# A change to a kernel

A Trainium2 kernel in Tile. Each change is traced through the code before it is run; then its result is given, and at the end why.

## The inputs

From the reference program:

~~~python
D_MODEL = 2048
BATCH = 1
SEQ = 256
DEPTH = 1
DEC_BATCH = 8
DEC_SEQ = 4
PAST_LEN = 256
PAGE_SIZE = 128
D_RNN = D_MODEL // 2
RNN_BLOCKS = 8
RNN_BLK = D_RNN // RNN_BLOCKS
RNN_CONV = 4
LRU_C = 8.0
HEAD_DIM = 128
D_ATT = D_MODEL // 2
N_HEADS = D_ATT // HEAD_DIM
N_KV = 2
HPG = N_HEADS // N_KV
KV_W = 2 * N_KV * HEAD_DIM
CMP_BLOCK = 32
CMP_STRIDE = 16
SLC_BLOCK = 64
TOPK = 8
WINDOW = 512
WIN_Q_BLOCK = 128
D_FF = 3 * D_MODEL
FFN_CONV = 3
D_IN = 2 * D_RNN + D_ATT + 3 * KV_W + 3 * N_HEADS + 2 * D_MODEL
RMS_EPS = 1e-6
NEG = -1e30
FORCE = 1e9
kernel_name = 'hawk_nsa_convffn_step'
~~~

The reference program's inputs, by name, type and shape:

~~~text
x_prompt: float32 [1, 256, 2048]
x_sample: float32 [8, 4, 2048]
cache_kv_cmp: float32 [1, 20, 128, 2, 2, 128]
cache_kv_slc: float32 [1, 20, 128, 2, 2, 128]
cache_kv_win: float32 [1, 8, 256, 2, 2, 128]
state_rnn_h: float32 [1, 8, 1024]
state_rnn_conv: float32 [1, 8, 3, 1024]
state_ffn_conv: float32 [1, 8, 2, 6144]
page_table: int32 [8, 2]
norm_mix: float32 [1, 2048]
w_in: float32 [1, 2048, 8728]
rnn_conv_w: float32 [1, 4, 1024]
rnn_conv_b: float32 [1, 1024]
rnn_wa: float32 [1, 8, 128, 128]
rnn_ba: float32 [1, 1024]
rnn_wx: float32 [1, 8, 128, 128]
rnn_bx: float32 [1, 1024]
rnn_lambda: float32 [1, 1024]
cmp_w: float32 [1, 2, 32, 128, 128]
cmp_pos: float32 [1, 2, 32, 128]
w_proj_rnn: float32 [1, 1024, 2048]
w_proj_att: float32 [1, 1024, 2048]
w_out: float32 [1, 2048, 2048]
norm_ffn: float32 [1, 2048]
ffn_w_gate: float32 [1, 2048, 6144]
ffn_w_up: float32 [1, 2048, 6144]
ffn_conv_w: float32 [1, 3, 6144]
ffn_conv_b: float32 [1, 6144]
ffn_w_down: float32 [1, 6144, 2048]
norm_final: float32 [2048]
~~~

## The kernel

This version passes the check below. Parts that the changes do not touch are left out, as marked.

~~~python
import math
from contextlib import ExitStack
import numpy as np
import concourse.bass as bass
import concourse.tile as tile
from concourse import mybir
from concourse._compat import with_exitstack
F32 = mybir.dt.float32
F32R = mybir.dt.float32r
BF16 = mybir.dt.bfloat16
I32 = mybir.dt.int32
AF = mybir.ActivationFunctionType
ALU = mybir.AluOpType
AX = mybir.AxisListType
PSUM = bass.MemoryType.PSUM
P = 128
D = 2048
NP = 256
NB = 8
TS = 4
NS = NB * TS
N = NP + NS
KD = D // P
DR = 1024
RB = DR // P
NH = 8
NG = 2
HPG = NH // NG
DFF = 6144
FB = DFF // P
NPOOL = 20
EPS = 1e-6
BIG = 1e30
SC = 1.0 / math.sqrt(P)
RW = 3 + NP + NB * (3 + TS)
RC = RW - 3
FW = 2 + NP + NB * (2 + TS)
FC = FW - 2
RS = 320
SLOPE = [2.0 ** -(h + 1) for h in range(NH)]
V_GM, V_GF, V_GL = 0, 16, 32
V_CW, V_CB, V_BA, V_BX, V_LAM = 48, 80, 88, 96, 104
V_FW, V_FB = 112, 256
V_N = 304
C_ID, C_NDP, C_NDC, C_CM, C_SL = 0, 128, 512, 544, 576
C_NDS, C_NDSC, C_SLR, C_REP, C_MP, C_RM = 584, 872, 1000, 1002, 1130, 1134
C_N = 1142
def constants():
    c = np.zeros((P, C_N), np.float32)
    t = np.arange(P)
    c[:, C_ID:C_ID + P] = np.eye(P)
    for o, t0, n in ((0, 0, 128), (128, 128, 256)):
        d = (t[:, None] + t0) - np.arange(n)[None, :]
        c[:, C_NDP + o:C_NDP + o + n] = np.where(d >= 0, -d, -BIG)
    for tb in range(2):
        n = np.arange(16)
        d = (t[:, None] + tb * 128) - (16 * n + 31)[None, :]
        ok = (d >= 0) & (n < 15)[None, :]
        c[:, C_NDC + 16 * tb:C_NDC + 16 * tb + 16] = np.where(ok, -d, -BIG)
        c[:, C_CM + 16 * tb:C_CM + 16 * tb + 16] = ok
    c[:, C_SL:C_SL + 8] = np.array(SLOPE)[None, :]
    b, p, s = t // 16, (t // 4) % 4, t % 4
    c[:, C_NDS:C_NDS + 256] = -(256 + s[:, None] - np.arange(256)[None, :])
    kb, ks = np.arange(NS) // TS, np.arange(NS) % TS
    ok = (b[:, None] == kb[None, :]) & (ks[None, :] <= s[:, None])
    c[:, C_NDS + 256:C_NDS + 288] = np.where(ok, -(s[:, None] - ks[None, :]), -BIG)
    kb, kn = t // 16, t % 16
    ok = (b[:, None] == kb[None, :]) & (kn < 15)[None, :]
    c[:, C_NDSC:C_NDSC + 128] = np.where(ok, -(256 + s[:, None] - (16 * kn + 31)[None, :]), -BIG)
    for g in range(NG):
        c[:, C_SLR + g] = np.array(SLOPE)[g * HPG + p]
    c[b * TS + s, C_REP + t] = 1.0
    c[t, C_MP + p] = 1.0
    c[t, C_RM + t // 16] = 1.0
    return c
@with_exitstack
def body(ctx, tc, a, o):
    nc = tc.nc
    V, S, G, T = nc.vector, nc.scalar, nc.gpsimd, nc.tensor
    ctx.enter_context(tc.manual_schedule())
    cst = ctx.enter_context(tc.tile_pool(name="cst", bufs=1))
    wt = ctx.enter_context(tc.tile_pool(name="wt", bufs=3))
    hp = ctx.enter_context(tc.tile_pool(name="hp", bufs=1))
    tmp = ctx.enter_context(tc.tile_pool(name="tmp", bufs=2))
    ps = ctx.enter_context(tc.tile_pool(name="ps", bufs=2, space=PSUM))
    def bank(tag, bufs):
        return lambda: ps.tile([P, 512], F32, tag=tag, name="ps_" + tag, bufs=bufs)
    psg, pss, pst, pso, psb = bank("g", 2), bank("s", 2), bank("t", 1), bank("o", 1), bank("b", 2)
    def pool(name, side="left", bufs=1):
        cm = tc.tile_pool(name=name, bufs=bufs, side=side, reuse_waits="tile")
        return cm, cm.__enter__()
    def close(cm):
        cm.__exit__(None, None, None)
    def w_tiles(src, shape=(8, P)):
        raw = wt.tile([P, *shape], F32, tag="raw", name="raw", bufs=4)
        if src is not None:
            nc.sync.dma_start(raw, src)
        return raw
    def w_parts(raw):
        shape = list(raw.shape)
        wh = wt.tile(shape, F32R, tag="wh", name="wh", bufs=3)
        wl = wt.tile(shape, F32R, tag="wl", name="wl", bufs=3)
        return wh, wl
    srcs = [a[w][j, i] for w, js in (("wxr", range(RB)), ("wgr", range(RB)), ("wq", range(NH)), ("wks", range(4)),
                                     ("wkw", range(2))) for j in js for i in range(2)]
    srcs += [a["wcm"][0, lh, k] for lh in range(2) for k in range(2)]
    srcs += [a["wkw"][j, i] for j in (2, 3) for i in range(2)] + [a["wgn"]]
    GN = len(srcs) - 1
    srcs += [a["wcm"][1, lh, k] for lh in range(2) for k in range(2)]
    for w, v in (("wga", "wpr"), ("wgb", "wpa")):
        for j in range(KD):
            srcs += [a[w][j, 0], a[w][j, 1], a[v][j]]
    srcs += [a["wo"][j, i] for j in range(KD) for i in range(2)]
    for hf in range(2):
        for f in range(hf * FB // 2, (hf + 1) * FB // 2):
            srcs += [a["wg"][f, 0], a["wg"][f, 1], a["wu"][f, 0], a["wu"][f, 1]]
        srcs += [a["wd"][hf, j, i] for j in range(KD) for i in range(3)]
    raws, ready, at_ = [], [], [0]
    def load_w():
        i = at_[0]
        at_[0] += 1
        while len(ready) < min(i + 3, len(srcs)):
            while len(raws) < min(len(ready) + 4, len(srcs)):
                src = srcs[len(raws)]
                raws.append(w_tiles(src, src.shape[1:]))
            n = len(ready)
            if n == GN:
                w = wt.tile([P, KD, 64], F32R, tag="wh", name="wg2", bufs=3)
                V.memset(w[:, :, 24:32].bitcast(F32), 0.0)
                ready.append((w[:, :, 0:24], w[:, :, 32:56], w))
            else:
                ready.append(w_parts(raws[n]))
            split(*ready[n][:2], raws[n])
        return ready[i]
    def split(hi, lo, src, eng=V):
        S.activation(hi, src, AF.Copy)
        eng.tensor_sub(lo, src, hi.bitcast(F32))
    def split3(part, src):
        rest = ap.tile([P, 512], F32, tag="rest", name="rest", bufs=2)
        shape = part(0).shape
        r = rest[:, :int(np.prod(shape[1:]))]
        if len(shape) == 3:
            r = r.rearrange("p (a b) -> p a b", b=shape[2])
        elif len(shape) == 4:
            r = r.rearrange("p (a b c) -> p a b c", b=shape[2], c=shape[3])
        S.activation(part(0), src, AF.Copy)
        yield r
        S.activation(part(1), r, AF.Copy)
        V.tensor_sub(part(2), r, part(1))
    def mm3(out, wh, wl, xh, xl, first, last):
        T.matmul(out, wh, xh, start=first, stop=False)
        T.matmul(out, wh, xl, start=False, stop=False)
        T.matmul(out, wl, xh, start=False, stop=last)
    def unit(out, n, xh, xl):
        for i in range(n):
            wh, wl = load_w()
            for k in range(8):
                kk = 8 * i + k
                mm3(out, wh[:, k], wl[:, k], xh[:, kk], xl[:, kk], kk == 0, kk == 8 * n - 1)
            if i < n - 1:
                yield
    late = []
    def run(gens, side=None):
        n = 0
        for g in gens:
            old, late[:] = late[:], []
            for _ in g:
                for f in old:
                    f()
                old, late[:] = late[:], []
                for f in (side or {}).get(n, ()):
                    f()
                n += 1
            late[:] = old + late
    vec = cst.tile([P, V_N], F32, name="vec")
    cs = cst.tile([P, C_N], F32, name="cs")
    ones = cst.tile([P, P], F32, name="ones")
    V.memset(ones, 1.0)
    mhalf = cst.tile([P, 4], F32, name="mhalf")
    V.memset(mhalf, -0.5)
    warm = tmp.tile([P, 4], F32, tag="rt", name="warm", bufs=1)
    ident = cs[:, C_ID:C_ID + P]
    def vcol(c, j):
        return vec[:, c + j:c + j + 1]
    def rows(pool, k, name, off, tag=None):
        t = pool.tile([P, k, RS], F32R, tag=tag or name, name=name)
        return t[:, :, off:off + N]
    hh = rows(hp, KD, "hh", 0)
    gap = hp.tile([P, 48], F32, tag="gap", name="gap")
    hl = rows(hp, KD, "hl", 8)
    def norm_in(x, gcol, hi, lo):
        S.activation(hi, x, AF.Copy, scale=gcol)
        V.scalar_tensor_tensor(lo, x, gcol, hi.bitcast(F32), op0=ALU.mult, op1=ALU.subtract)
    def squares(acc, x, first):
        if first:
            G.tensor_mul(acc[:, :N], x, x)
        else:
            sq = tmp.tile([P, N], F32, tag="sx", name="sq", bufs=2)
            G.tensor_mul(sq, x, x)
            G.tensor_add(acc[:, :N], acc[:, :N], sq)
    def new_acc():
        acc = tmp.tile([P, 384], F32, tag="cv", name="acc")
        V.memset(acc[:, N:], 0.0)
        return acc
    def rms_sum(q, acc, first, last):
        for tb in range(3):
            T.matmul(q[:, tb:tb + 1], acc[:, tb * P:(tb + 1) * P], ones[:, 0:1], start=first and tb == 0, stop=last,
                     skip_group_check=True)
    def rms_root(q):
        ms = tmp.tile([P, 4], F32, tag="ms", name="ms", bufs=1)
        V.tensor_scalar(ms[:, :3], q[:, :3], 1.0 / D, EPS, op0=ALU.mult, op1=ALU.add)
        rt = tmp.tile([P, 4], F32, tag="rt", name="rt", bufs=1)
        G.tensor_tensor(rt[:, :3], ms[:, :3], mhalf[:, :3], op=ALU.pow)
        return rt
    def rms_bcast(rt):
        q = pss()
        for tb in range(3):
            n = min(P, N - tb * P)
            T.matmul(q[:, tb * P:tb * P + n], rt[:, tb:tb + 1].to_broadcast([P, P]), ident[:, :n], start=True, stop=True)
        return q
    def rms_rows(q):
        rb = tmp.tile([P, N], F32, tag="rb", name="rb", bufs=1)
        S.activation(rb, q[:, :N], AF.Copy)
        return rb
    def wake(q, n):
        for _ in range(n):
            T.matmul(q[:, :P], ones, ones, start=True, stop=True)
    zcm, zp = pool("zp")
    q_sb = zp.tile([P, NH, N], F32, name="q_sb")
    xcm, xp = pool("xp", side="right")
    acc = new_acc()
    acc2 = q_sb[:, 0:2]
# ... lines 233 to 235 left out
    def x_load(c):
        xc = xp.tile([P, 2, N], F32, tag="xc", name="xc", bufs=3)
        raw = w_tiles(None)
        for k0, k1 in ((0, 1), (1, 2)) if c < 2 else ((0, 2),):
            nc.sync.dma_start(xc[:, k0:k1], a["x"][:, 2 * c + k0:2 * c + k1])
            (nc.sync if c + k0 else nc.scalar).dma_start(raw[:, 4 * k0:4 * k1], a["wkc"][c][:, 4 * k0:4 * k1])
        if c == 5:
            nc.sync.dma_start(vec[:, KD:], a["vec"][:, KD:])
            nc.sync.dma_start(cs, a["cst"])
        return xc, raw
    def x_squares(c, xc):
        i = 0 if c == 0 else 2 + 2 * (c % 2)
        sq = q_sb[:, i:i + 2]
        S.activation(sq, xc, AF.Square)
        return sq
    prev = None
    for c in range(8):
        xc, raw = x_load(c)
        if c == 0:
            S.activation(warm, mhalf, AF.Copy)
        wh, wl = w_parts(raw)
        for k2 in range(2):
            k = 2 * c + k2
            if c == 0:
                w4 = slice(4 * k2, 4 * k2 + 4)
                V.tensor_copy(wh[:, w4], raw[:, w4])
                norm_in(xc[:, k2], vcol(V_GM, k), hh[:, k], hl[:, k])
                V.tensor_sub(wl[:, w4], raw[:, w4], wh[:, w4].bitcast(F32))
                continue
            norm_in(xc[:, k2], vcol(V_GM, k), hh[:, k], hl[:, k])
            if c == 1:
                w4 = slice(4 * k2, 4 * k2 + 4)
                split(wh[:, w4], wl[:, w4], raw[:, w4])
            elif k2 == 0:
                split(wh, wl, raw)
        if prev is not None and c > 1:
            V.tensor_add(acc2, acc2, prev)
        prev = x_squares(c, xc)
        for k2 in range(2):
            k = 2 * c + k2
            if c == 0:
                for n, (w, x) in enumerate(((wh, hh), (wh, hl), (wl, hh))):
                    for j in range(4):
                        T.matmul(kz[j][:, :N], w[:, 4 * k2 + j], x[:, k], start=k == 0 and n == 0, stop=False)
            else:
                for j in range(4):
                    mm3(kz[j][:, :N], wh[:, 4 * k2 + j], wl[:, 4 * k2 + j], hh[:, k], hl[:, k], False, k == KD - 1)
    close(xcm)
    ycm, yp = pool("yp")
    kcm, kp = pool("kp", side="right")
    kv = [(yp if i else kp).tile([P, 4, N], F32, name=f"kv{i}") for i in range(3)]
    gt = yp.tile([56, N], F32, name="gt")
    kc = [yp.tile([P, NG, 9, 16], F32, name=f"kc{c}") for c in range(2)]
    yh = yp.tile([P, RB, N], F32R, name="yh")
    yl = yp.tile([P, RB, N], F32R, name="yl")
    rcm, rp = pool("rp", side="right")
    xr = rp.tile([P, RB, RW], F32, name="xr")
    gr = rp.tile([P, RB, N], F32, name="gr")
    st = rp.tile([P, RB, NB, 3], F32, name="st")
    h0 = rp.tile([P, RB, NB], F32, name="h0")
    A = rp.tile([P, RB, RW], F32, name="A")
    B = rp.tile([P, RB, RW], F32, name="B")
    C = rp.tile([P, RB, RW], F32, name="C")
    orn = rp.tile([P, RB, 36], F32, name="orn")
    nc.sync.dma_start(st, a["rcs"])
    nc.sync.dma_start(h0, a["rh0"])
    rb = None
    def samp(t):
        return t[:, :, 3 + NP:].rearrange("p k (b t) -> p k b t", t=3 + TS)
    def ptok(t):
        return t.rearrange("p (b t) -> p b t", t=TS)
# ... lines 307 to 310 left out
    def xr_out(j, q):
        V.tensor_mul(xr[:, j, 3:3 + NP], q[:, :NP], rb[:, :NP])
        V.tensor_mul(xs[:, j, :, 3:], ptok(q[:, NP:N]), ptok(rb[:, NP:]))
    qx = [psg(), psg()]
    lam = vec[:, V_LAM:V_LAM + 8]
    lt = [rp.tile([P, 8], F32, name=f"lt{i}") for i in range(6)]
    sp4 = rp.tile([P, 8], F32, name="sp4")
    mone = rp.tile([P, 1], F32, name="mone")
    V.memset(mone, -1.0)
    def r_lam0():
        V.tensor_scalar(lt[0], lam, -1.0, None, op0=ALU.mult)
        V.tensor_tensor(lt[1], lam, lt[0], op=ALU.min)
        S.activation(lt[2], lt[1], AF.Exp)
    def r_lam1():
        V.tensor_scalar(lt[3], lt[2], 2.0, None, op0=ALU.add)
        V.reciprocal(lt[3], lt[3])
        V.tensor_mul(lt[3], lt[3], lt[2])
        V.tensor_mul(lt[4], lt[3], lt[3])
        V.tensor_scalar(lt[5], lt[4], 1.0 / 19.0, None, op0=ALU.mult)
        for n in (17, 15, 13, 11, 9, 7, 5, 3):
            V.scalar_tensor_tensor(lt[5], lt[5], 1.0 / n, lt[4], op0=ALU.add, op1=ALU.mult)
        V.scalar_tensor_tensor(lt[5], lt[5], 1.0, lt[3], op0=ALU.add, op1=ALU.mult)
        V.tensor_scalar(lt[0], lt[0], 0.0, 4.0, op0=ALU.max, op1=ALU.mult)
        V.scalar_tensor_tensor(sp4, lt[5], 8.0, lt[0], op0=ALU.mult, op1=ALU.add)
# ... lines 335 to 355 left out
    pt_i = cst.tile([1, 2 * NB], I32, name="pt_i")
    nc.sync.dma_start(pt_i, a["pt"])
    pages = []
    def page(i):
        return bass.ds(pages[i], 1)
    def unit_xr(j):
        q = psg()
        yield from unit(q[:, :N], 2, hh, hl)
        xr_out(j, q)
        yield
    def unit_gr(j):
        q = psg()
        yield from unit(q[:, :N], 2, hh, hl)
        V.tensor_mul(gr[:, j], q[:, :N], rb)
        yield
    def unit_q(j):
        q = psg()
        yield from unit(q[:, :N], 2, hh, hl)
        V.scalar_tensor_tensor(q_sb[:, j], q[:, :N], SC / SLOPE[j], rb, op0=ALU.mult, op1=ALU.mult)
        yield
    def unit_kv(br, j):
        q = psg()
        yield from unit(q[:, :N], 2, hh, hl)
        V.tensor_mul(kv[br][:, j], q[:, :N], rb)
        if j == 3:
            nc.gpsimd.dma_start(o[f"kv{br}"], kv[br])
        yield
    cvs = {}
    def r_conv0(j):
        cv = tmp.tile([P, RC], F32, tag="cv", name="cv")
        S.activation(cv, xr[:, j, 3:3 + RC], AF.Identity, scale=vcol(V_CW + 24, j), bias=vcol(V_CB, j))
        wab = rp.tile([P, 2, P], F32, tag="wab", name="wab", bufs=2)
        nc.gpsimd.dma_start(wab, a["wab"][j])
        cvs[j] = cv, wab
    def r_conv1(j):
        cv = cvs[j][0]
        for w in range(3):
            V.scalar_tensor_tensor(cv, xr[:, j, w:w + RC], vcol(V_CW + 8 * w, j), cv, op0=ALU.mult, op1=ALU.add)
    def r_parts(j):
        cv, wab = cvs[j]
        cvp = [rp.tile([P, RC], F32R, tag=f"cv{i}", name=f"cv{i}", bufs=2) for i in range(2)]
        wp = [rp.tile([P, 2, P], F32R, tag=f"wab{i}", name=f"wab{i}", bufs=2) for i in range(2)]
        split(*cvp, cv, G)
        split(*wp, wab, G)
        cvs[j] = cv, wp, cvp
    def r_gate0(j):
        cv, wp, cvp = cvs[j]
        q = pss(), pss()
        for i in range(2):
            mm3(q[i][:, :RC], wp[0][:, i], wp[1][:, i], *cvp, True, True)
        cvs[j] = cv, *q
    def r_gate1(j):
        cv, pr, pi = cvs[j]
        S.activation(A[:, j, :RC], pr[:, :RC], AF.Sigmoid, bias=vcol(V_BA, j))
        S.activation(C[:, j, :RC], pi[:, :RC], AF.Sigmoid, bias=vcol(V_BX, j))
        S.activation(A[:, j, :RC], A[:, j, :RC], AF.Tanh, scale=sp4[:, j:j + 1])
        G.tensor_mul(C[:, j, :RC], C[:, j, :RC], cv)
        G.tensor_scalar(B[:, j, :RC], A[:, j, :RC], 1.0, None, op0=ALU.add)
    def r_gate2(j):
        V.reciprocal(B[:, j, :RC], B[:, j, :RC])
    def r_gate3(j):
        S.activation(B[:, j, :RC], B[:, j, :RC], AF.Identity, scale=2.0, bias=mone)
    def r_sqrt(j):
        S.activation(A[:, j:j + 2, :RC], A[:, j:j + 2, :RC], AF.Sqrt)
    def r_gelu(j):
        S.activation(gr[:, j:j + 2], gr[:, j:j + 2], AF.Gelu_apprx_tanh)
    def r_scan0(j):
        V.scalar_tensor_tensor(A[:, j, :RC], B[:, j, :RC], 1.0, A[:, j, :RC], op0=ALU.add, op1=ALU.mult)
        V.tensor_mul(A[:, j, :RC], A[:, j, :RC], C[:, j, :RC])
    def r_scan1(j):
        V.tensor_tensor_scan(C[:, j, :NP], B[:, j, :NP], A[:, j, :NP], 0.0, op0=ALU.mult, op1=ALU.add)
    def r_samples():
        for t in range(TS):
            pv = h0 if t == 0 else samp(C)[:, :, :, t - 1]
            V.tensor_mul(samp(C)[:, :, :, t], samp(B)[:, :, :, t], pv)
            V.tensor_add(samp(C)[:, :, :, t], samp(C)[:, :, :, t], samp(A)[:, :, :, t])
        G.tensor_copy(orn[:, :, 0:1], C[:, :, NP - 1:NP])
        G.tensor_copy(orn[:, :, 1:9], samp(C)[:, :, :, TS - 1])
        G.tensor_copy(orn[:, :, 9:12], xr[:, :, NP:NP + 3])
        for j in range(RB):
            G.tensor_copy(orn[:, j, 12:36].rearrange("p (b t) -> p b t", t=3), xs[:, j, :, TS:TS + 3])
        nc.gpsimd.dma_start(o["rnn"], orn)
    def r_out0(j):
        y = gr[:, j]
        V.tensor_mul(y[:, :NP], C[:, j, :NP], y[:, :NP])
        V.tensor_mul(ptok(y[:, NP:]), samp(C)[:, j, :, 0:TS], ptok(y[:, NP:]))
    def r_out1(j):
        split(yh[:, j], yl[:, j], gr[:, j])
    side = {}
    def at(n, f, *args):
        side.setdefault(n, []).append(lambda: f(*args))
    for j in range(RB):
        for i, f in ((0, r_conv0), (1, r_conv1), (2, r_parts), (3, r_gate0), (4, r_gate1), (6, r_gate2), (7, r_gate3)):
# ... lines 449 to 457 left out
    at(37, r_samples)
    run([unit_xr(j) for j in range(2, RB)] + [unit_gr(j) for j in range(RB)] + [unit_q(j) for j in range(NH)], side)
    close(rcm)
    ccm, cp = pool("cp", side="right")
    zero = cp.tile([P, 2], F32R, name="zero")
    V.memset(zero.bitcast(F32), 0.0)
    pos = cp.tile([P, 2, 32], F32, name="pos")
    nc.gpsimd.dma_start(pos, a["pos"])
    def cmp_load(c, b):
        if not pages:
            pages.extend(nc.sync.value_load(pt_i[0:1, i:i + 1], min_val=0, max_val=NPOOL - 1) for i in range(2 * NB))
        sg = cp.tile([P, 2, 16, 16], F32, tag="sg", name="sg", bufs=8)
        for pg in range(2):
            nc.sync.dma_start(sg[:, pg], a["cmp"][page(2 * b + pg), c].rearrange("o p l n -> (o p) l n"))
        sgs[c, b] = sg
    sgs, chs = {}, {}
    def cmp_rows(t, b):
        return t[:, :, 2:290].rearrange("p l (a x s) -> p a l x s", a=2, s=9)[:, :, :, :, b]
    def cmp_prompt(t, g):
        return t[:, :, 2:290].rearrange("p l (n g s) -> p l n g s", g=2, s=9)[:, :, :, g, 8]
    def cmp_tiles(c, lh):
        ch = cp.tile([P, 8, 292], F32R, tag="ch", name="ch", bufs=2)
        cl = cp.tile([P, 8, 292], F32R, tag="cl", name="cl", bufs=2)
        l0 = 8 * lh
        for g in range(NG):
            split(cmp_prompt(ch, g), cmp_prompt(cl, g),
                  kv[0][:, c * 2 + g, :NP].rearrange("p (n l) -> p l n", l=16)[:, l0:l0 + 8, :])
        for k in range(2):
            for g in range(2):
                split(ch[:, :, 290 * k + g], cl[:, :, 290 * k + g], pos[:, c, 16 * k + l0:16 * k + l0 + 8])
        chs[c, lh] = ch, cl
    def cmp_split(c, lh, b):
        (ch, cl), sg = chs[c, lh], sgs[c, b]
        split(cmp_rows(ch, b), cmp_rows(cl, b), sg[:, :, 8 * lh:8 * lh + 8, :])
# ... lines 492 to 507 left out
    def cmp_out(c, pc):
        pb = tmp.tile([P, 2], F32, tag="pb", name="pb")
        V.tensor_copy(pb, pc[:, 0:2])
        V.tensor_add(pb, pc[:, 272:274], pb)
        for g in range(NG):
            V.tensor_scalar(kc[c][:, g, :, 0:15], pc[:, 2:272].rearrange("p (n g s) -> p s n g", s=9, g=2)[:, :, :, g],
                            pb[:, 0:1], None, op0=ALU.add)
    def unit_gn():
        w = load_w()[2]
        q = psg()
        for k in range(KD):
            T.matmul(q[:56, :N], w[:, k, 0:56], hh[:, k], start=k == 0, stop=False)
            T.matmul(q[:56, :N], w[:, k, 0:56], hl[:, k], start=False, stop=k == KD - 1)
        V.tensor_mul(gt, q[:56, :N], rb[:56])
        yield
    V.memset(kc[0], 0.0)
    V.memset(kc[1], 0.0)
    side = {}
    at(0, cmp_tiles, 0, 0)
    at(1, cmp_tiles, 0, 1)
# ... lines 528 to 537 left out
    run([unit_kv(1, j) for j in range(4)] + [unit_kv(2, 0), unit_kv(2, 1), unit_cmp(0), unit_kv(2, 2), unit_kv(2, 3),
                                             unit_gn(), unit_cmp(1)], side)
    close(ccm)
    close(kcm)
    mcm, mp = pool("mp", side="right")
    mA = mp.tile([P, KD, N], F32, name="mA")
    acm, ap = pool("ap")
    def unit_gate(w, j):
        q = psg()
        yield from unit(q[:, :N], 2, hh, hl)
        th = tmp.tile([P, N], F32, tag="th", name="th")
        V.tensor_mul(th, q[:, :N], rb)
        S.activation(th, th, AF.Tanh, scale=0.5)
        return th
    def part_a(j):
        th = yield from unit_gate(a["wga"], j)
        yield
        q = psg()
        yield from unit(q[:, :N], 1, yh, yl)
        V.scalar_tensor_tensor(mA[:, j], th, 1.0, q[:, :N], op0=ALU.add, op1=ALU.mult)
        yield
    gts = ap.tile([P, 3, 24], F32, name="gts")
    gs = ap.tile([P, 6], F32, name="gs")
    def p_gates():
        gq = pst()
        V.memset(gts, 0.0)
        for tb in range(3):
            n = min(P, N - tb * P)
            T.transpose(gq[:n, tb * 64:tb * 64 + 56], gt[:, tb * P:tb * P + n], ident[:56, :56])
        for tb in range(3):
            n = min(P, N - tb * P)
            S.activation(gts[:n, tb], gq[:n, tb * 64:tb * 64 + 24], AF.Copy)
            V.tensor_add(gts[:n, tb], gq[:n, tb * 64 + 32:tb * 64 + 56], gts[:n, tb])
        S.activation(gts, gts, AF.Tanh, scale=0.5)
        V.tensor_scalar(gts, gts, 0.5, 0.5, op0=ALU.mult, op1=ALU.add)
    def p_rows():
        gq = pst()
        T.matmul(gq[:, :24], cs[:NS, C_REP:C_REP + P], gts[:NS, 2], start=True, stop=True)
        so = tmp.tile([P, NB, 16], F32, tag="sx", name="so", bufs=2)
        gsr = so.rearrange("p a b -> p (a b)")[:, :24].rearrange("p (x h) -> p x h", h=HPG)
        V.tensor_mul(gsr, gq[:, :24].rearrange("p (x h) -> p x h", h=HPG),
                     cs[:, C_MP:C_MP + HPG].unsqueeze(1).to_broadcast([P, 6, HPG]))
        V.tensor_reduce(gs, gsr, axis=AX.X, op=ALU.add)
    qs = ap.tile([P, NG, NB, 16], F32, name="qs")
    qr = ap.tile([P, NG, NB, 3, 16], BF16, name="qr")
    def p_queries():
        for g in range(NG):
            V.tensor_copy(qs[:, g].rearrange("p b (h t) -> p b h t", t=TS),
                          q_sb[:, g * HPG:(g + 1) * HPG, NP:].rearrange("p h (b t) -> p b h t", t=TS))
    def p_queries3():
        for g in range(NG):
            for r in split3(lambda x: qr[:, g, :, x], qs[:, g]):
                V.tensor_sub(r, qs[:, g], qr[:, g, :, 0])
    vn = ap.tile([P, 2, NG, 2, P], F32, name="vn")
    vs = ap.tile([NS, 2, NG, P], F32, name="vs")
    def p_values(br, g):
        q = psb()
        for tb in range(2):
            T.transpose(q[:, tb * P:(tb + 1) * P], kv[br][:, 2 + g, tb * P:(tb + 1) * P], ident)
        T.transpose(q[:NS, 256:384], kv[br][:, 2 + g, NP:], ident)
        S.activation(vn[:, br - 1, g], q[:, :256].rearrange("p (b e) -> p b e", b=2), AF.Copy)
        S.activation(vs[:, br - 1, g], q[:NS, 256:384], AF.Copy)
    vcs = ap.tile([P, NG, P], F32, name="vcs")
    vcp = ap.tile([P, NH, P], F32, name="vcp")
    def p_cmp_copy():
        vr = pct[:, :P].rearrange("p (h n) -> p h n", n=16)
        for h in range(NH):
            G.tensor_copy(vr[:, h], kc[1][:, h // HPG, 8])
    def p_cmp_values():
        vr = pct[:, :P].rearrange("p (h n) -> p h n", n=16)
        q = pss()
        for g in range(NG):
            T.transpose(q[:, P + g * P:2 * P + g * P], kc[1][:, g, 0:8].rearrange("p b n -> p (b n)"), ident)
        T.transpose(q[:, 0:P], vr.rearrange("p h n -> p (h n)"), ident)
        rest = ap.tile([P, 512], F32, tag="rest", name="vc", bufs=2)
        S.activation(rest[:, :P], q[:, :P], AF.Copy)
        G.tensor_mul(vcp, rest[:, :P].unsqueeze(1).to_broadcast([P, NH, P]),
                     cs[:, C_RM:C_RM + NH].unsqueeze(2).to_broadcast([P, NH, P]))
        S.activation(vcs, q[:, P:3 * P].rearrange("p (g e) -> p g e", g=2), AF.Copy)
    pcs = ap.tile([P, 2, NH, 16], F32, name="pcs")
    t16 = ap.tile([P, 2, NH], F32, name="t16")
    pct = ap.tile([P, NP], F32, name="pct")
    def p_cmp_score(h0):
        if h0 == 0:
            sx["pc"] = pss()
        for h in range(h0, h0 + 2):
            for tb in range(2):
                T.matmul(sx["pc"][:, tb * 128 + h * 16:tb * 128 + h * 16 + 16], q_sb[:, h, tb * P:(tb + 1) * P],
                         kc[0][:, h // HPG, 8], start=True, stop=True)
    def p_cmp_soft():
        q = sx["pc"]
        for tb in range(2):
            V.tensor_add(pcs[:, tb], q[:, tb * 128:tb * 128 + 128].rearrange("p (h n) -> p h n", n=16),
                         cs[:, C_NDC + 16 * tb:C_NDC + 16 * tb + 16].unsqueeze(1).to_broadcast([P, NH, 16]))
        V.tensor_reduce(t16, pcs, axis=AX.X, op=ALU.max)
        for tb in range(2):
            G.tensor_sub(pcs[:, tb], pcs[:, tb], t16[:, tb].unsqueeze(2).to_broadcast([P, NH, 16]))
            G.tensor_mul(pcs[:, tb], pcs[:, tb], cs[:, C_SL:C_SL + 8].unsqueeze(2).to_broadcast([P, NH, 16]))
    def p_cmp_exp():
        S.activation(pcs, pcs, AF.Exp)
    def p_cmp_mask():
        def rows(tb):
            return cs[:, C_CM + 16 * tb:C_CM + 16 * tb + 16].unsqueeze(1).to_broadcast([P, NH, 16])
        for tb in range(2):
            G.tensor_mul(pcs[:, tb], pcs[:, tb], rows(tb))
    def p_cmp_norm():
        V.tensor_reduce(t16, pcs, axis=AX.X, op=ALU.add)
        V.tensor_scalar(t16, t16, 1e-30, None, op0=ALU.max)
        V.reciprocal(t16, t16)
        V.tensor_mul(t16, t16, gts[:, 0:2, 0:8])
        for tb in range(2):
            G.tensor_mul(pcs[:, tb], pcs[:, tb], t16[:, tb].unsqueeze(2).to_broadcast([P, NH, 16]))
    def p_cmp_turn():
        q = pss()
        for tb in range(2):
            T.transpose(q[:, tb * P:(tb + 1) * P], pcs[:, tb].rearrange("p h n -> p (h n)"), ident)
        S.activation(pct, q[:, :NP], AF.Copy)
    def soft0(key, sp, segs, nd, scale, gates):
        pr = ap.tile([P, 384], F32, tag="pr", name="pr", bufs=5)
        both = ap.tile([P, 4], F32, tag="mx", name="mx", bufs=5)
        mx, sm = both[:, 0:2], both[:, 2:4]
        for i, (s0, s1) in enumerate(segs):
            V.tensor_tensor_reduce(pr[:, s0:s1], sp[:, s0:s1], nd[:, s0:s1], 1.0, -3e38, op0=ALU.add, op1=ALU.max,
                                   accum_out=mx[:, i:i + 1])
        V.tensor_scalar(mx[:, :len(segs)], mx[:, :len(segs)], scale, -1.0, op0=ALU.mult, op1=ALU.mult)
        sx[key] = pr, mx, sm, segs, scale, gates
    def soft1(key):
        pr, mx, sm, segs, scale, gates = sx[key]
        for i, (s0, s1) in enumerate(segs):
            S.activation(pr[:, s0:s1], pr[:, s0:s1], AF.Exp, scale=scale, bias=mx[:, i:i + 1], accum_out=sm[:, i:i + 1])
    def soft2(key):
        pr, mx, sm, segs, scale, gates = sx[key]
        n = len(segs)
        V.tensor_scalar(sm[:, :n], sm[:, :n], 1e-30, None, op0=ALU.max)
        V.reciprocal(sm[:, :n], sm[:, :n])
        V.tensor_mul(sm[:, :n], sm[:, :n], gates)
    def soft3(key):
        pr, mx, sm, segs, scale, gates = sx[key]
        for i, (s0, s1) in enumerate(segs):
            S.activation(pr[:, s0:s1], pr[:, s0:s1], AF.Copy, scale=sm[:, i:i + 1])
    sx, pts, heads, pTs = {}, {}, {}, {}
    def h_score(h, br):
        g = h // HPG
        sp = pss()
        kT = kv[br][:, g]
        T.matmul(sp[:, 0:128], q_sb[:, h, 0:P], kT[:, 0:P], start=True, stop=True)
        T.matmul(sp[:, 128:384], q_sb[:, h, P:NP], kT[:, 0:NP], start=True, stop=True)
        soft0((h, br), sp, ((0, 128), (128, 384)), cs[:, C_NDP:C_NDP + 384], SLOPE[h], gts[:, 0:2, br * 8 + h])
    def h_turn(h, br):
        q = pst()
        for i in range(3):
            T.transpose(q[:, i * P:(i + 1) * P], sx[h, br][0][:, i * P:(i + 1) * P], ident)
        pTs[h, br] = ap.tile([P, 384], F32, tag="pT", name="pT", bufs=2)
        S.activation(pTs[h, br], q[:, :384], AF.Copy)
    def h_value(h, br):
        g = h // HPG
        if br == 1:
            heads[h] = pso()
        ot, pT = heads[h], pTs[h, br]
        T.matmul(ot[:, :NP], vn[:, br - 1, g, 0], pT[:, 0:NP], start=br == 1, stop=False)
        T.matmul(ot[:, P:NP], vn[:, br - 1, g, 1], pT[:, NP:384], start=False, stop=False)
        if br == 2:
            T.matmul(ot[:, :NP], vcp[:, h], pct, start=False, stop=True)
            S.activation(q_sb[:, h, :NP], ot[:, :NP], AF.Copy)
    def kslc(t, b):
        for pg in range(2):
            nc.sync.dma_start(t[:, pg], a["slk"][page(2 * b + pg)].rearrange("o p g t -> (o p) g t"))
    def vslc(t, b):
        for pg in range(2):
            nc.sync.dma_start(t[:, pg], a["slv"][page(2 * b + pg)].rearrange("o p g t -> (o p) g t"))
    def kwin(t, b):
        nc.sync.dma_start(t, a["wik"][b])
    def vwin(t, b):
        nc.sync.dma_start(t, a["wiv"][b])
    def s_load(kind, load, b):
        sx["raw", kind, b] = ap.tile([P, 2, NG, P], F32, tag="kt", name="kt", bufs=2)
        load(sx["raw", kind, b], b)
    def s_parts0(kind, b):
        raw = sx["raw", kind, b]
        k3 = ap.tile([P, 3, 2, NG, P], BF16, tag="k3", name="k3", bufs=3)
        g = split3(lambda x: k3[:, x], raw)
        G.tensor_sub(next(g), raw, k3[:, 0])
        sx[kind, b] = k3, g
    def s_parts1(kind, b):
        k3, g = sx[kind, b]
        for _ in g:
            pass
    def s_key(br, b):
        if b == 3:
            sx["ss"] = ap.tile([P, NG, 2, NB, 16], F32, tag="ss", name="ss")
        if b % 4 == 0:
            sx["s"] = [psb(), psb()]
        k3 = sx[f"k{br}", b][0]
        for g in range(NG):
            sT = sx["s"][g][:, :384].rearrange("p (a b x r) -> p a b x r", a=2, b=4, x=3)
            for pg in range(2):
                for x in range(3):
                    T.matmul(sT[:, pg, b % 4], k3[:, x, pg, g], qr[:, g, b], start=x == 0, stop=x == 2)
        if b % 4 == 3:
            for g in range(NG):
                sT = sx["s"][g][:, :384].rearrange("p (a b x r) -> p a b x r", a=2, b=4, x=3)
                V.tensor_reduce(sx["ss"][:, g, :, b - 3:b + 1], sT.rearrange("p a b x r -> p a b r x"), axis=AX.X,
                                op=ALU.add)
    def s_soft(br, g):
        ss = sx["ss"][:, g].rearrange("p a b r -> p (a b r)")
        sp = pss()
        for pg in range(2):
            T.transpose(sp[:, pg * P:(pg + 1) * P], ss[:, pg * P:(pg + 1) * P], ident)
        T.matmul(sp[:, 256:288], qs[:, g].rearrange("p b r -> p (b r)"), kv[br][:, g, NP:], start=True, stop=True)
        soft0(("p", br, g), sp, ((0, 288),), cs[:, C_NDS:C_NDS + 288], cs[:, C_SLR + g:C_SLR + g + 1],
              gs[:, br * 2 + g:br * 2 + g + 1])
    def s_turn(br, g):
        pr = sx["p", br, g][0]
        q = pss()
        for pg in range(2):
            T.transpose(q[:, pg * P:(pg + 1) * P], pr[:, pg * P:(pg + 1) * P], ident)
        T.transpose(q[:NS, 256:384], pr[:, 256:288], ident)
        pT = ap.tile([P, 2, NB, 3, 16], BF16, tag=f"pTs{br}{g}", name="pTs")
        pN = ap.tile([NS, NB, 16], F32, tag=f"pNs{br}{g}", name="pNs")
        src = q[:, :256].rearrange("p (a b r) -> p a b r", a=2, r=16)
        gen = split3(lambda x: pT[:, :, :, x], src)
        r = next(gen)
        V.tensor_copy(pN, q[:NS, 256:384].rearrange("p (b r) -> p b r", r=16))
        V.tensor_sub(r, src, pT[:, :, :, 0])
        pts[br, g] = (pT, pN, gen)
    def s_turn1(br, g):
        for _ in pts[br, g][2]:
            pass
    def s_cmp_soft(g):
        sp = pss()
        T.matmul(sp[:, :P], qs[:, g].rearrange("p b r -> p (b r)"), kc[0][:, g, 0:8].rearrange("p b n -> p (b n)"),
                 start=True, stop=True)
        soft0(("c", g), sp, ((0, 128),), cs[:, C_NDSC:C_NDSC + P], cs[:, C_SLR + g:C_SLR + g + 1], gs[:, g:g + 1])
    pcT = ap.tile([P, NG, NB, 16], F32, name="pcT")
    def s_cmp_turn():
        qt = pss()
        for g in range(NG):
            T.transpose(qt[:, g * P:(g + 1) * P], sx["c", g][0][:, :P], ident)
        V.tensor_copy(pcT, qt[:, :256].rearrange("p (g b r) -> p g b r", g=2, r=16))
    def s_first():
        sx["o"] = [psb()[:, :384].rearrange("p (b x r) -> p b x r", b=NB, x=3) for _ in range(NG)]
        for g in range(NG):
            ot = sx["o"][g]
            T.matmul(ot[:, :, 0], vcs[:, g], pcT[:, g], start=True, stop=False, skip_group_check=True)
            T.matmul(ot[:, :, 0], vs[:, 0, g], pts[1, g][1], start=False, stop=False, skip_group_check=True)
    def s_first2():
        for g in range(NG):
            T.matmul(sx["o"][g][:, :, 0], vs[:, 1, g], pts[2, g][1], start=False, stop=False, skip_group_check=True)
    def s_value(br, b):
        v3 = sx[f"v{br}", b][0]
        for g in range(NG):
            for pg in range(2):
                for x in range(3):
                    T.matmul(sx["o"][g][:, b], v3[:, x, pg, g], pts[br, g][0][:, pg, b], start=False,
                             stop=br == 2 and pg == 1 and x == 2, skip_group_check=True)
    def s_last():
        for g in range(NG):
            dst = q_sb[:, g * HPG:(g + 1) * HPG, NP:].rearrange("p h (b t) -> p b h t", t=TS)
            so = tmp.tile([P, NB, 16], F32, tag="sx", name="so", bufs=2)
            S.activation(so, sx["o"][g][:, :, 2], AF.Copy)
            V.tensor_add(so, sx["o"][g][:, :, 1], so)
            V.tensor_add(dst, sx["o"][g][:, :, 0].rearrange("p b (h t) -> p b h t", t=TS),
                         so.rearrange("p b (h t) -> p b h t", t=TS))
    side = {}
    at(0, p_queries)
    at(0, p_values, 1, 0)
    at(1, p_values, 1, 1)
    at(0, p_gates)
    at(1, p_queries3)
    at(2, p_values, 2, 0)
    at(3, p_values, 2, 1)
    for i in range(4):
        at(i, p_cmp_score, 2 * i)
    at(3, p_cmp_soft)
    at(3, p_cmp_copy)
    at(4, p_rows)
    at(5, p_cmp_exp)
    at(6, p_cmp_mask)
    at(6, p_cmp_values)
    at(8, p_cmp_norm)
    at(10, p_cmp_turn)
    for br, kind, load, n in ((1, "k1", kslc, 1), (2, "k2", kwin, 11), (1, "v1", vslc, 26), (2, "v2", vwin, 34)):
        for b in range(NB):
            m = n + b + (b // 4 if kind[0] == "k" else 0)
            at(m + 5, s_key if kind[0] == "k" else s_value, br, b)
    for i in range(2 * NH):
        n, h, br = 4 + int(i * 2.5), i // 2, 1 + i % 2
        at(n, h_score, h, br)
        at(n + 1, soft1, (h, br))
        at(n + 2, soft2, (h, br))
        at(n + 3, soft3, (h, br))
        at(n + 5, h_turn, h, br)
        at(n + 6, h_value, h, br)
    for g in range(NG):
        for n, key, first, last in ((15 + 2 * g, ("p", 1, g), (s_soft, 1, g), (s_turn, 1, g)),
                                    (25 + 2 * g, ("p", 2, g), (s_soft, 2, g), (s_turn, 2, g)),
                                    (7 + g, ("c", g), (s_cmp_soft, g), None)):
            at(n, *first)
            at(n + 1, soft1, key)
            at(n + 2, soft2, key)
            at(n + 3, soft3, key)
            if last:
                at(n + 5, *last)
                at(n + 6, s_turn1, *last[1:])
    at(12, s_cmp_turn)
    side.setdefault(30, []).insert(0, s_first)
    side.setdefault(38, []).insert(0, s_first2)
    for br, kind, load, n in ((1, "k1", kslc, 1), (2, "k2", kwin, 11), (1, "v1", vslc, 26), (2, "v2", vwin, 34)):
        for b in range(NB):
            m = n + b + (b // 4 if kind[0] == "k" else 0)
            at(m + 3, s_parts1, kind, b)
            at(m + 2, s_parts0, kind, b)
            at(m + 1, s_load, kind, load, b)
    at(46, s_last)
    run([part_a(j) for j in range(KD)], side)
    close(acm)
    close(ycm)
    fcm, fp = pool("fp", side="right")
    x2 = fp.tile([P, KD, N], F32, name="x2")
    fco = fp.tile([P, FB, 18], F32, name="fco")
    for c in range(4):
        nc.gpsimd.dma_start(x2[:, 4 * c:4 * c + 4], a["x"][:, 4 * c:4 * c + 4])
    fst = fp.tile([P, FB, 2 * NB], F32, name="fst")
    nc.gpsimd.dma_start(fst, a["fst"])
    ucm, up = pool("up")
    mh = rows(up, KD, "mh", 32)
    ml = rows(up, KD, "ml", 24)
    oh = rows(up, NH, "oh", 32)
    ol = rows(up, NH, "ol", 24)
    def o_parts():
        for h in range(NH):
            split(oh[:, h], ol[:, h], q_sb[:, h])
    def part_b(j):
        th = yield from unit_gate(a["wgb"], j)
        yield
        q = psg()
        yield from unit(q[:, :N], 1, oh, ol)
        m = tmp.tile([P, N], F32, tag="sx", name="m", bufs=2)
        V.scalar_tensor_tensor(m, th, 1.0, q[:, :N], op0=ALU.add, op1=ALU.mult)
        G.tensor_add(m, m, mA[:, j])
        late.append(lambda: split(mh[:, j], ml[:, j], m))
        yield
    run([part_b(j) for j in range(KD)], {0: [o_parts]})
    h2h = rows(hp, KD, "h2h", 0, "hh")
    h2l = rows(hp, KD, "h2l", 8, "hl")
    acc = new_acc()
    def unit_o(j):
        q = psg()
        yield from unit(q[:, :N], 2, mh, ml)
        V.scalar_tensor_tensor(x2[:, j], q[:, :N], 0.5, x2[:, j], op0=ALU.mult, op1=ALU.add)
        late.append(lambda: o_next(j))
        yield
    def o_next(j):
        norm_in(x2[:, j], vcol(V_GF, j), h2h[:, j], h2l[:, j])
        squares(acc, x2[:, j], j == 0)
    run([unit_o(j) for j in range(KD)])
    close(ucm)
    close(zcm)
    gcm, gp = pool("gp")
    gh = rows(gp, FB // 2, "gh", 32)
    gl = rows(gp, FB // 2, "gl", 24)
    def ffn_gate(f, qg):
        u = tmp.tile([P, FW], F32, tag="sx", name="u", bufs=2)
# ... lines 901 to 907 left out
        cv = tmp.tile([P, FW], F32, tag="cv", name="cv")
# ... lines 909 to 913 left out
    def ffn_conv(f, u, cv):
        for w in range(2):
            V.scalar_tensor_tensor(cv[:, :FC], u[:, w:w + FC], vcol(V_FW + 48 * w, f), cv[:, :FC], op0=ALU.mult, op1=ALU.add)
        S.activation(cv[:, :FC], cv[:, :FC], AF.Gelu_apprx_tanh)
    def ffn_up(i, qu, cv):
        t = tmp.tile([P, N], F32, tag="th", name="t")
        V.tensor_mul(t, qu[:, :N], rb)
        V.tensor_mul(t[:, :NP], t[:, :NP], cv[:, :NP])
        V.tensor_mul(ptok(t[:, NP:]), ptok(t[:, NP:]), cv[:, 2 + NP:].rearrange("p (b t) -> p b t", t=2 + TS)[:, :, 0:TS])
        late.append(lambda: split(gh[:, i], gl[:, i], t))
    def unit_ffn(f, i):
        qg = psg()
        yield from unit(qg[:, :N], 2, h2h, h2l)
        cv = ffn_gate(f, qg)
        yield
        qu = psg()
        yield from unit(qu[:, :N], 2, h2h, h2l)
        ffn_up(i, qu, cv)
        yield
    def flush():
        for f in late:
            f()
        late.clear()
# ... lines 937 to 955 left out
    def unit_d(hf, j, post):
        q = psg()
        yield from unit(q[:, :N], 3, gh, gl)
        V.tensor_add(x2[:, j], q[:, :N], x2[:, j])
        if post:
            post(j)
        yield
    run([unit_ffn(f, f) for f in range(1, FB // 2)])
    run([unit_d(0, j, None) for j in range(KD)])
    run([unit_ffn(f, f - FB // 2) for f in range(FB // 2, FB)])
    nc.gpsimd.dma_start(o["ffn"], fco)
    acc = new_acc()
    ex = tmp.tile([P, 384], F32, tag="cv", name="ex")
    V.memset(ex[:, N:], 0.0)
    def post(j):
        if j == KD - 1:
            S.activation(ex[:, :N], x2[:, j], AF.Square)
        else:
            squares(acc, x2[:, j], j == 0)
        S.activation(x2[:, j], x2[:, j], AF.Copy, scale=vcol(V_GL, j))
# ... lines 976 to 983 left out
    for n, (eng, j0, j1) in enumerate(((V, 0, 1), (V, 1, 2), (V, 2, 3), (G, 3, 4), (V, 4, 6), (G, 6, 7), (V, 7, 9), (V, 9, 11),
                                       (G, 11, 12), (V, 12, 14), (V, 14, 15), (V, 15, 16))):
        y = x2[:, j0:j1]
        eng.tensor_mul(y, y, (rb if eng is G else q[:, :N]).unsqueeze(1).to_broadcast([P, j1 - j0, N]))
        (nc.sync, nc.scalar)[n % 2].dma_start(o["y"][:, j0:j1], y)
    close(gcm)
    close(fcm)
    close(mcm)
def _ca(v):
    return np.ascontiguousarray(v)
def _blocks(w):
    k, m = w.shape
    return _ca(w.reshape(k // 1024, 8, P, m // P, P).transpose(3, 0, 2, 1, 4))
def _cols(v, n):
    return v.reshape(n, P).T
# ... lines 999 to 1040 left out
OUTS = {
# ... lines 1042 to 1044 left out
def unpack(g):
    y = g["y"].transpose(2, 1, 0).reshape(N, D)
    res = [_ca(y[:NP]).reshape(1, NP, D), _ca(y[NP:]).reshape(NB, TS, D)]
    kv = [g[f"kv{i}"].transpose(2, 1, 0).reshape(N, 2, NG, P) for i in range(3)]
    p = [_ca(k[:NP]).reshape(1, 1, NP, 2, NG, P) for k in kv]
    s = [_ca(k[NP:]).reshape(1, NB, TS, 2, NG, P) for k in kv]
    s[2] = np.concatenate([g["win"].reshape(1, NB, NP - TS, 2, NG, P), s[2]], 2)
    rn = g["rnn"].transpose(2, 1, 0).reshape(36, DR)
    ff = g["ffn"].transpose(2, 1, 0).reshape(18, DFF)
    p += [_ca(rn[0]).reshape(1, 1, DR), _ca(rn[9:12]).reshape(1, 1, 3, DR), _ca(ff[:2]).reshape(1, 1, 2, DFF)]
    s += [_ca(rn[1:9]).reshape(1, NB, DR), _ca(rn[12:]).reshape(1, NB, 3, DR), _ca(ff[2:]).reshape(1, NB, 2, DFF)]
    return tuple(res + p + s)
def kernel(**inputs):
# ... lines 1058 to 1062 left out
    for name, v in packed.items():
        arrays[f"in_{name}_dram"] = v
        a[name] = nc.dram_tensor(f"in_{name}_dram", v.shape, mybir.dt.from_np(v.dtype), kind="ExternalInput").ap()
    for name, shape in OUTS.items():
        o[name] = nc.dram_tensor(f"out_{name}_dram", shape, F32, kind="ExternalOutput").ap()
# ... lines 1068 to 1072 left out
~~~

## The check

Each version is built for the chip and then run in the instruction-level simulator with its race detector on. The run must end, and the outputs must be finite and agree with the reference within bounds. A version can fail by a data race, a semaphore race, a deadlock, NaN or inf, wrong values, a read of memory that it has not written, or a refusal by the build. The simulator fills memory that was never written with NaN and refuses most reads of bytes that still belong to an earlier tile. Tile gives a tile its slot at its first write; tiles of one tag take their slots in the order in which the code first writes them, while other ready work may be reordered; a deadlock over slots is found when the kernel is built.

## Change 1, to the kernel above

~~~diff
--- before.py
+++ after.py
@@ -92,7 +92,7 @@
     def close(cm):
         cm.__exit__(None, None, None)
     def w_tiles(src, shape=(8, P)):
-        raw = wt.tile([P, *shape], F32, tag="raw", name="raw", bufs=4)
+        raw = wt.tile([P, *shape], F32, tag="raw", name="raw", bufs=3)
         if src is not None:
             nc.sync.dma_start(raw, src)
         return raw
@@ -120,7 +120,7 @@
         i = at_[0]
         at_[0] += 1
         while len(ready) < min(i + 3, len(srcs)):
-            while len(raws) < min(len(ready) + 4, len(srcs)):
+            while len(raws) < min(len(ready) + 3, len(srcs)):
                 src = srcs[len(raws)]
                 raws.append(w_tiles(src, src.shape[1:]))
             n = len(ready)
@@ -653,8 +653,8 @@
             T.transpose(q[:, tb * P:(tb + 1) * P], pcs[:, tb].rearrange("p h n -> p (h n)"), ident)
         S.activation(pct, q[:, :NP], AF.Copy)
     def soft0(key, sp, segs, nd, scale, gates):
-        pr = ap.tile([P, 384], F32, tag="pr", name="pr", bufs=5)
-        both = ap.tile([P, 4], F32, tag="mx", name="mx", bufs=5)
+        pr = ap.tile([P, 384], F32, tag="pr", name="pr", bufs=4)
+        both = ap.tile([P, 4], F32, tag="mx", name="mx", bufs=4)
         mx, sm = both[:, 0:2], both[:, 2:4]
         for i, (s0, s1) in enumerate(segs):
             V.tensor_tensor_reduce(pr[:, s0:s1], sp[:, s0:s1], nd[:, s0:s1], 1.0, -3e38, op0=ALU.add, op1=ALU.max,
@@ -714,7 +714,7 @@
         load(sx["raw", kind, b], b)
     def s_parts0(kind, b):
         raw = sx["raw", kind, b]
-        k3 = ap.tile([P, 3, 2, NG, P], BF16, tag="k3", name="k3", bufs=3)
+        k3 = ap.tile([P, 3, 2, NG, P], BF16, tag="k3", name="k3", bufs=4)
         g = split3(lambda x: k3[:, x], raw)
         G.tensor_sub(next(g), raw, k3[:, 0])
         sx[kind, b] = k3, g
@@ -801,54 +801,56 @@
     side = {}
     at(0, p_queries)
     at(0, p_values, 1, 0)
-    at(1, p_values, 1, 1)
+    at(0, p_values, 1, 1)
     at(0, p_gates)
+    at(0, p_cmp_score, 0)
+    at(0, p_cmp_score, 2)
     at(1, p_queries3)
     at(2, p_values, 2, 0)
-    at(3, p_values, 2, 1)
-    for i in range(4):
-        at(i, p_cmp_score, 2 * i)
+    at(2, p_values, 2, 1)
+    at(2, p_rows)
+    at(2, p_cmp_score, 4)
+    at(2, p_cmp_score, 6)
     at(3, p_cmp_soft)
     at(3, p_cmp_copy)
-    at(4, p_rows)
+    at(4, p_cmp_values)
     at(5, p_cmp_exp)
     at(6, p_cmp_mask)
-    at(6, p_cmp_values)
     at(8, p_cmp_norm)
     at(10, p_cmp_turn)
-    for br, kind, load, n in ((1, "k1", kslc, 1), (2, "k2", kwin, 11), (1, "v1", vslc, 26), (2, "v2", vwin, 34)):
+    samples = ((1, "k1", kslc, 6), (2, "k2", kwin, 14), (1, "v1", vslc, 24), (2, "v2", vwin, 34))
+    for br, kind, load, n in samples:
         for b in range(NB):
-            m = n + b + (b // 4 if kind[0] == "k" else 0)
-            at(m + 5, s_key if kind[0] == "k" else s_value, br, b)
+            at(n + b // 2 * 2 - 2, s_parts1, kind, b)
     for i in range(2 * NH):
-        n, h, br = 4 + int(i * 2.5), i // 2, 1 + i % 2
+        n, h, br = 4 + 2 * (i + i // 4), i // 2, 1 + i % 2
         at(n, h_score, h, br)
         at(n + 1, soft1, (h, br))
         at(n + 2, soft2, (h, br))
         at(n + 3, soft3, (h, br))
-        at(n + 5, h_turn, h, br)
+        at(n + 4, h_turn, h, br)
         at(n + 6, h_value, h, br)
     for g in range(NG):
-        for n, key, first, last in ((15 + 2 * g, ("p", 1, g), (s_soft, 1, g), (s_turn, 1, g)),
-                                    (25 + 2 * g, ("p", 2, g), (s_soft, 2, g), (s_turn, 2, g)),
-                                    (7 + g, ("c", g), (s_cmp_soft, g), None)):
+        for n, key, first, last in ((14 + 2 * g, ("p", 1, g), (s_soft, 1, g), (s_turn, 1, g)),
+                                    (22 + 2 * g, ("p", 2, g), (s_soft, 2, g), (s_turn, 2, g)),
+                                    (6 + 2 * g, ("c", g), (s_cmp_soft, g), None)):
             at(n, *first)
             at(n + 1, soft1, key)
             at(n + 2, soft2, key)
             at(n + 3, soft3, key)
             if last:
-                at(n + 5, *last)
-                at(n + 6, s_turn1, *last[1:])
+                at(n + 4, *last)
+                at(n + 5, s_turn1, *last[1:])
     at(12, s_cmp_turn)
-    side.setdefault(30, []).insert(0, s_first)
-    side.setdefault(38, []).insert(0, s_first2)
-    for br, kind, load, n in ((1, "k1", kslc, 1), (2, "k2", kwin, 11), (1, "v1", vslc, 26), (2, "v2", vwin, 34)):
+    at(24, s_first)
+    at(34, s_first2)
+    for br, kind, load, n in samples:
         for b in range(NB):
-            m = n + b + (b // 4 if kind[0] == "k" else 0)
-            at(m + 3, s_parts1, kind, b)
-            at(m + 2, s_parts0, kind, b)
-            at(m + 1, s_load, kind, load, b)
-    at(46, s_last)
+            m = n + b // 2 * 2
+            at(m, s_key if kind[0] == "k" else s_value, br, b)
+            at(m - 3, s_parts0, kind, b)
+            at(m - 4, s_load, kind, load, b)
+    at(42, s_last)
     run([part_a(j) for j in range(KD)], side)
     close(acm)
     close(ycm)
~~~

### Trace

**1. The hunks.**
- `w_tiles`: tag `raw` goes from 4 slots to 3.
- `load_w`: the DMA look-ahead goes from `len(ready) + 4` to `+ 3`.
- `soft0`: tags `pr` and `mx` go from 5 slots to 4.
- `s_parts0`: tag `k3` goes from 3 slots to 4.
- `side` table: many steps are renumbered, and samples run in pairs. This touches tags `kt`, `k3`, `rest`, `ss`, `pr`, `mx`, `pT`, and PSUM tags `s`, `t`, `o`, `b`.

**2. Step range.** `part_a` yields three times, so 16 units give steps 0 to 47. The last entry is `h_value` for i=15: n = 4 + 2·(15+3) = 40, step 46. Every entry runs.

**3. `raw` with 3 slots.** The first `load_w` writes raws 0, 1, 2 and then runs `split` on raw 0. With `len(ready)` = 1 it writes raw 3, whose slot was freed by that split. Each later DMA n+2 follows the split of raw n−1. `x_load` holds one raw per trip. Lines 335 to 355 and part of `unit_cmp` are left out. In the printed lines three tiles are live at most.

**4. Space.** Per partition: `raw` −4096 bytes, `pr` −1536, `k3` +3·2·2·128·2 = +3072. The net is a decrease of about 2.5 KiB.

**5. Order inside a step.** It follows the `at` calls: fixed entries, `s_parts1`, heads by i, the `g` loop, `s_cmp_turn`, `s_first`, `s_first2`, the sample loop, `s_last`. The values of m are 6,6,8,8,10,10,12,12 for k1, 14 to 20 for k2, 24 to 30 for v1 and 34 to 40 for v2. Loads sit at m−4, `s_parts0` at m−3, `s_parts1` at m−2.

**6. `kt` (2) and `k3` (4).** Two `kt` tiles are loaded at step 2 and last read at step 3 by `G.tensor_sub(next(g), raw, k3[:, 0])`. The next pair loads at step 4. For `k3`, b0 and b1 are written at 3, b2 and b3 at 5, which makes four. `s_key` frees b0 and b1 at 6, and b4 and b5 arrive at 7. The last pair is written at 37 and read at 40. Both tags fit.

**7. `pr` and `mx` (4).** Head n values are 4,6,8,10,14,16,18,20,24,…,40. Head tile Hi lives from n to `h_turn` at n+4, which precedes the score of Hi+2 in the same step.
- Step 6: H0, H1, c0.
- Step 8: H0 freed, then H2 and c1: four.
- Step 10: H1 freed, then H3: four.
- Step 12: H2 freed; `s_cmp_turn` frees c0 and c1.
- Step 16: H4, p10, H5, p11: four.
- Step 18: H4 freed, H6 makes four, `s_turn` frees p10.
- Step 26: p20, H8, p21, H9: four, then p20 freed.
- From step 30 on: two at most.

The peak equals the slot count. `mx` is last read by `soft3` at n+3, a step earlier than `pr`.

**8. `pT`, `ss`, PSUM.** `h_value` of i at n+6 is listed before `h_turn` of i+1, so two `pT` slots suffice. `ss` has one slot: written at 8 and 12, read by `s_soft` at 14 and 16. The second `ss` is made at `b == 3` of k2, step 16, after `s_soft(1, 1)` in that step; it is complete at 20 and read at 22 and 24. Tag `b` is held over 6–8, 10–12, 14–16, 18–20 and 24–42, two banks each time, without overlap. `sx["pc"]` holds one `s` bank from step 0 to 3, and every other `pss()` is consumed inside its function.

**9. Moved reads and their writers.** `p_rows` at 2 reads `gts` from step 0. `p_cmp_values` at 4 reads `pct[:, :P]` from `p_cmp_copy` at 3. `h_value(0, 2)` at 12 reads `pct` from `p_cmp_turn` at 10 and `vcp` from 4. `s_first` at 24 reads `pcT` (12) and `pts[1, g]` (18, 20, finished at 19, 21), and precedes `s_value` in step 24, so its `start=True` opens the banks. `s_first2` at 34 reads `pts[2, g]` from 26 and 28. `s_last` at 42 follows the last `s_value` at 40. Each read has an earlier writer.

**10. Tag `rest` (2), unchanged in size.** `split3` makes the tile, `s_parts0` writes it, and the last readers are in `s_parts1`: `S.activation(part(1), r, AF.Copy)` and `V.tensor_sub(part(2), r, part(1))`. Pairs now fill both slots from each odd step 3, 5, …, 17, 21, …, 27, 31, …, 37 into the next even step. Does another user fall into such a window?
- `p_queries3` at 1 frees its tiles at once.
- `s_turn` at 18, 26 and 28 comes after `s_parts1` in the step; at 20 both slots are free.
- `s_turn1` at 19, 21, 27 and 29 comes before any `s_parts0` of its step.
- `p_cmp_values` at 4 runs `rest = ap.tile([P, 512], F32, tag="rest", name="vc", bufs=2)`.

The last one is inside a window. `at(4, p_cmp_values)` is a fixed entry, so it stands ahead of `s_parts1` for k1 b0 and b1, whose tiles were written at step 3. In the passing version one sample tile was live when `vc` was written at step 6; now two are.

**11. Following it.** The first write of `vc` is `S.activation(rest[:, :P], q[:, :P], AF.Copy)` on ScalarE, and it needs a third slot. A slot frees only after `S.activation(part(1), r, AF.Copy)`, also on ScalarE and later in the code. The Trainium skill, page "PSUM — Partial Sum Buffer", states that the ScalarE queue is strict FIFO. If the two are queued in code order, the `vc` copy waits for an instruction behind it: a cycle.

The way out is reordering: `s_parts1` writes no new tile and its inputs are ready from step 3, so a scheduler free to move ready work could put it first. The body opens with `ctx.enter_context(tc.manual_schedule())`, and the `side` and `late` tables place each instruction by hand, which points to code order being kept. Nothing printed here says what that line permits.

**12. Weighing.** Steps 3 to 9 close with counts and writers in place, and no operand, shape or engine changed. One fault stands: three `rest` tiles wanted against two slots at step 4, with the waiting write and the freeing read on the same engine in the wrong order. Under the manual schedule the build should meet this as a deadlock over slots before anything runs. The version passes only if `s_parts1` is lifted ahead of the `vc` copy, which remains a real possibility. The forecast is a deadlock.

Verdict before the run: it deadlocks (chance of passing: 40 in 100).

### Result

The version deadlocked.

~~~text
DeadlockException: Deadlock detected!
Tile vc_3742 (needed by I-3743, InstActivation from kernel.py::613) is waiting for a slot of tag 'rest' of pool 'ap' (bufs=2); all of that tag's slots are held by rest_3698, rest_3702.
Tile raw_3808 (needed by I-3809, InstDMACopy from kernel.py::97) is waiting for a slot of tag 'raw' (without tag= or offset=, a tile's tag is its name) of pool 'wt' (bufs=3); all of that tag's slots are held by raw_3652, raw_3705, raw_3765.
Tile ps_s_3847 (needed by I-3848, InstMatmult from kernel.py::683) is waiting for a slot of tag 's' of pool 'ps' (bufs=2); all of that tag's slots are held by ps_s_3738, ps_s_3750.
If the tiles on a line above must be live at the same time, raise bufs= for their tag or give some of them another tag.
  line 1070, in kernel: with tile.TileContext(nc) as tc:
~~~

## Trying a fix

Steps 10 and 11 of the trace found this: `vc_3742` is the fixed entry at 4, and `rest_3698` and `rest_3702` are the pair from step 3. The waits of `raw_3808` and `ps_s_3847` likely follow from it. `vc` needs a step at whose start both slots are free.

~~~diff
--- before.py
+++ after.py
@@ -814,5 +814,5 @@
     at(3, p_cmp_soft)
     at(3, p_cmp_copy)
-    at(4, p_cmp_values)
+    at(5, p_cmp_values)
     at(5, p_cmp_exp)
     at(6, p_cmp_mask)
~~~

At step 5 the fixed entry follows the `s_parts1` pair of step 4 and precedes the next `s_parts0` pair, so `vc` finds a free `rest` slot and releases it within the function. `pct` still holds the copied values until step 10, and `vcp` is ready before step 12. The recounted `pr`, `k3`, `kt` and PSUM tags fit. The remaining risk is a hidden fault in left-out lines around the three `raw` slots, which is small. Chance of passing: 90 in 100.

The patched version passed the check.

The run confirms that `at(5, p_cmp_values)` passes the whole check, which includes the three `raw` slots and the left-out lines; it was not run on a chip. The patch cures the fault for the check and gives up only the change's placing of `p_cmp_values` at step 4. The paragraph before the run says `vc` "needs a step at whose start both slots are free"; one free slot is enough. Step 3, after `p_cmp_copy`, looks equally possible but was not run.

## Why change 1 failed

The rule that decides the case comes from the message and the code: the tiles of one tag that are live together may not exceed its `bufs`, and a first write that finds no slot free cannot stand in an engine's order ahead of the read that frees one, or of an instruction on which that read depends, when these are not moved forward. The same `vc` line stood in the passing kernel at step 6, where staggered samples left one sample tile live, two with `vc`, and so within the two slots.

On a chip. The build stops while the instructions are being ordered, so no program exists and nothing reaches a chip.

The trace in hindsight. Steps 10 and 11 decided it, and their counts hold. One clause of step 7 is too wide: `h_turn` of Hi shares a step with the score of Hi+2 only when i mod 4 is 0 or 1, and otherwise comes two steps before it; the counts listed in that step are right. Its clause that `mx` is last read a step earlier than `pr` is false for `c0`, whose `soft3` is at 9 and whose `pr` is last read at 12; `mx` still fits. Step 12 puts the freeing read on the same engine as the waiting write, but the last read of a sample's `rest` tile is `V.tensor_sub(part(2), r, part(1))` on VectorE; it depends on the ScalarE copy that writes `part(1)`, and that copy stands behind the `vc` copy, so the cycle remains. The result settles the doubt left open in steps 11 and 12: `s_parts1` was not lifted ahead of the `vc` copy. Step 11 rested on a guess about `tc.manual_schedule()`. Step 3 rested partly on left-out lines; `raw` appears in the message, but the patched version keeps three `raw` slots and passes, so that closure holds.

To carry over. When a change renumbers a hand-placed step table, recount the live tiles of every tag at each step, including tags whose `bufs` did not change and tiles that share a tag under another name. Check the order inside the step: where instructions are not moved forward, as under this kernel's `tc.manual_schedule()`, a first write that finds no slot free must not stand ahead, on its engine, of the read that frees one or of an instruction on which that read depends.
